# A change to a kernel

A Trainium2 kernel in Tile for eight cores. Each change is traced through the code before it is run; then its result is given, and at the end why.

## The inputs

From the reference program:

~~~python
D_MODEL = 2048
BATCH = 1
SEQ = 256
DEPTH = 1
S5_WIDTH = D_MODEL // 4
S5_GROUP = 16
S5_GROUPS = S5_WIDTH // S5_GROUP
S5_STATE = 64
LRU_WIDTH = 3 * D_MODEL // 4
LRU_HEADS = 12
LRU_HEAD_DIM = LRU_WIDTH // LRU_HEADS
CONV_WIDTH = 4
LRU_C = 8.0
IN_COLS = S5_WIDTH + 2 * LRU_WIDTH + 2 * D_MODEL
MOE_GROUPS = 4
EXPERTS_PER_GROUP = 8
N_EXPERTS = MOE_GROUPS * EXPERTS_PER_GROUP
TOP_K = 2
EXPERT_FF = D_MODEL // 8
NORM_EPS = 1e-6
kernel_name = 'hybrid_s5_rglru_hmoe_block'
~~~

The reference program's inputs, by name, type and shape, before any split over the cores:

~~~text
x: bfloat16 [1, 256, 2048]
norm_mix_w: bfloat16 [1, 2048]
w_in: bfloat16 [1, 2048, 7680]
b_gate: bfloat16 [1, 4096]
s5_lam_re: bfloat16 [1, 32, 64]
s5_lam_im: bfloat16 [1, 32, 64]
s5_log_step: bfloat16 [1, 32]
s5_b_re: bfloat16 [1, 32, 64, 16]
s5_b_im: bfloat16 [1, 32, 64, 16]
s5_c_re: bfloat16 [1, 32, 16, 64]
s5_c_im: bfloat16 [1, 32, 16, 64]
s5_d: bfloat16 [1, 512]
s5_w_glu: bfloat16 [1, 512, 512]
s5_b_glu: bfloat16 [1, 512]
lru_conv_w: bfloat16 [1, 4, 1536]
lru_conv_b: bfloat16 [1, 1536]
lru_w_a: bfloat16 [1, 12, 128, 128]
lru_b_a: bfloat16 [1, 1536]
lru_w_x: bfloat16 [1, 12, 128, 128]
lru_b_x: bfloat16 [1, 1536]
lru_lambda: bfloat16 [1, 1536]
w_proj_s5: bfloat16 [1, 512, 2048]
w_proj_lru: bfloat16 [1, 1536, 2048]
w_out: bfloat16 [1, 2048, 2048]
norm_ffn_w: bfloat16 [1, 2048]
w_router_group: bfloat16 [1, 2048, 4]
b_router_group: bfloat16 [1, 4]
w_router_expert: bfloat16 [1, 2048, 32]
b_router_expert: bfloat16 [1, 32]
w_e_gate: bfloat16 [1, 32, 2048, 256]
w_e_up: bfloat16 [1, 32, 2048, 256]
w_e_down: bfloat16 [1, 32, 256, 2048]
norm_final_w: bfloat16 [2048]
~~~

## The kernel

This version passes the check below. Parts that the changes do not touch are left out, as marked.

~~~python
import math
import concourse.bass as bass
from concourse import mybir
BF = mybir.dt.bfloat16
F32 = mybir.dt.float32
ACT = mybir.ActivationFunctionType
ALU = mybir.AluOpType
AX = mybir.AxisListType
# ... lines 9 to 15 stand in the diff
def input_shard_spec():
    return {
        "s5_lam_re": (None, ALL8, None),
# ... lines 19 to 36 left out
def kernel(tc, ins, outs):
    nc = tc.nc
    V, S, P, T = nc.vector, nc.scalar, nc.gpsimd, nc.tensor
    pid = nc.sync.partition_id()
    vpid = nc.vector.partition_id()
    head0 = nc.sync.snap(pid + pid // 2)
    headu = nc.sync.snap(pid // 2 * 3 + pid % 2 * 2)
# ... lines 44 to 49 stand in the diff
        tc.sbuf_pool(name="wts", bufs=1) as wp,
        tc.sbuf_pool(name="cst", bufs=1) as cp,
        tc.sbuf_pool(name="act", bufs=1) as ap,
        tc.sbuf_pool(name="rot", bufs=1) as rp,
        tc.psum_pool(name="ps", bufs=8) as pp,
    ):
        n_ps = [0]
        def ps(shape, dt=F32):
            n_ps[0] += 1
            return pp.tile(shape, dt, tag="ps", name=f"ps{n_ps[0]}")
        def gather(dst, src, pattern, sizes=None):
            with tc.collective(replica_groups=RG, shared_outs=[dst], sems=1) as cc:
                (r,) = cc.sems
                n = cc.remote_dma_broadcast_einops(dst, src, remote_sem=r, repeat=pattern, sizes=sizes)
                cc.wait_inc(r, n, acquire=[dst])
        def after(dma, other, why):
            tc.add_manual_dep(dma.ins, other.ins.name, mybir.DependencyInfo(mybir.DependencyClass.Sync, mybir.DependencyReason.DATA), reason=why)
        warm = cp.tile([128, 4], F32, name="warm")
        V.memset(warm[:], 0.5)
        S.activation(out=warm[:, 1:2], in_=warm[:, 0:1], func=ACT.Exp)
        zz = cp.tile([128, 512], BF, name="zz")
        V.memset(zz[:], 0.0)
        pw = cp.tile([128, 2], F32, name="pw")
        V.memset(pw[:, 0:1], -0.5)
        V.memset(pw[:, 1:2], 0.5)
        idf = cp.tile([128, 128], F32, name="idf")
        P.memset(idf[:], 0.0)
        P.affine_select(out=idf[:], in_=idf[:], pattern=[[-1, 128]], compare_op=ALU.not_equal, fill=1.0, base=0, channel_multiplier=1)
        idb = cp.tile([128, 128], BF, name="idb")
        P.tensor_copy(out=idb[:], in_=idf[:])
        x_sb = ap.tile([128, 2, 2048], BF, tag="C", name="x_sb")
# ... lines 81 to 90 left out
        itt = ap.tile([128, 256], F32, tag="yt", name="itt")
# ... lines 92 to 103 left out
        nc.sync.dma_start(out=wx, in_=w_in[:, :, bass.ds(head0 * 128 + 512, 256)])
        wu = wp.tile([128, 16, 64], BF, name="wu")
        nc.sync.dma_start(out=wu[:], in_=w_in[:, :, bass.ds(pid * 64, 64)])
        wax = cp.tile([128, 2, 2, 128], BF, name="wax")
        for i, nm in enumerate(("lru_w_a", "lru_w_x")):
            nc.sync.dma_start(out=wax[:, i], in_=ins[nm][0, bass.ds(head0, 2)].rearrange("h i j -> i h j"))
        lcw = cp.tile([128, 2, 4], BF, name="lcw")
        for k in range(4):
            nc.sync.dma_start(out=lcw[:, :, k], in_=ins["lru_conv_w"][0, k, bass.ds(head0 * 128, 256)].rearrange("(h p) -> p h", p=128))
# ... lines 113 to 115 left out
        for i, hd in enumerate((headu, heads)):
            nc.sync.dma_start(out=wy[:, :, 128 * i : 128 * i + 128], in_=w_in[:, :, bass.ds(hd * 128 + 2048, 128)])
# ... lines 118 to 120 left out
        for i in range(2):
            nc.sync.dma_start(
                out=bg[:, i, :], in_=ins["b_gate"][0, bass.ds(pid * 256 + 2048 * i, 256)].rearrange("(m p) -> p m", p=128)
            )
        for i in range(2):
            nc.sync.dma_start(out=wgt[:, i], in_=w_in[:, :, bass.ds(pid * 256 + 3584 + 2048 * i, 256)])
        wps = wp.tile([128, 4, 256], BF, name="wps")
# ... lines 128 to 134 stand in the diff
        wr = cp.tile([128, 2, 36], BF, name="wr")
        nc.sync.dma_start(out=wr[:, :, 0:4], in_=ins["w_router_group"][0].rearrange("(m p) e -> p m e", p=128))
        nc.sync.dma_start(out=wr[:, :, 4:36], in_=ins["w_router_expert"][0].rearrange("(m p) e -> p m e", p=128))
        nfr = cp.tile([128, 2], BF, name="nfr")
        nc.sync.dma_start(out=nfr[:], in_=ins["norm_ffn_w"][0, bass.ds(pid * 256, 256)].rearrange("(m p) -> p m", p=128))
        nfb = cp.tile([128, 256], BF, name="nfb")
        nc.sync.dma_start(out=nfb[:], in_=ins["norm_ffn_w"][0:1, bass.ds(pid * 256, 256)].to_broadcast([128, 256]))
        brt = cp.tile([128, 36], BF, name="brt")
        nc.sync.dma_start(out=brt[:, 0:4], in_=ins["b_router_group"][0:1, :].to_broadcast([128, 4]))
        nc.sync.dma_start(out=brt[:, 4:36], in_=ins["b_router_expert"][0:1, :].to_broadcast([128, 32]))
        wf4 = cp.tile([4, 512], BF, name="wf4")
        nc.sync.dma_start(out=wf4[:], in_=ins["norm_final_w"].rearrange("(j c) -> j c", j=4))
        wg = wp.tile([128, 4, 2, 16, 256], BF, name="wg")
        wd = wp.tile([128, 4, 2, 2048], BF, tag="w32", name="wd")
        chunks = []
        for e in range(4):
            for i, nm in enumerate(("w_e_gate", "w_e_up")):
                chunks.append((wg[:, e, i], ins[nm][0, e].rearrange("(p k) f -> p k f", k=16)))
        for e in range(4):
            chunks.append((wd[:, e], ins["w_e_down"][0, e].rearrange("(f p) d -> p f d", p=128)))
# ... lines 155 to 167 left out
        for _ in range(6):
            T.matmul(wps0[:], lhsT=idb[:], rhs=zz[:], start=True, stop=True)
        ssq = cp.tile([128, 2], F32, name="ssq")
        junk = ap.tile([128, 2048], BF, tag="B", name="junk")
        S.activation(out=junk[:], in_=x_sb[:, 0, :], func=ACT.Square, accum_out=ssq[:, 0:1])
        prm = cp.tile([128, 24, 2], F32, name="prm")
        (LR, LI, STP, EM, TH, RR, AB, SN, CS, NR, NI, DEN, CR, CI, T1, T2) = (prm[:, i, :] for i in range(16))
        V.tensor_copy(out=prm[:, 0:2, :], in_=lam[:])
# ... lines 176 to 178 left out
        V.tensor_tensor(out=TH, in0=LI, in1=STP, op=ALU.mult)
        V.tensor_tensor(out=EM, in0=LR, in1=STP, op=ALU.mult)
        nwf = cp.tile([128, 16], F32, name="nwf")
        V.tensor_copy(out=nwf[:], in_=nw[:])
# ... lines 183 to 185 left out
        V.tensor_scalar(out=an1[:, 1], in0=TH, scalar1=1.0 / TWO_PI, scalar2=MAGIC, op0=ALU.mult, op1=ALU.add)
        V.tensor_scalar(out=an1[:, 1], in0=an1[:, 1], scalar1=MAGIC, scalar2=None, op0=ALU.subtract)
        V.scalar_tensor_tensor(out=an1[:, 0], in0=an1[:, 1], scalar=-TWO_PI, in1=TH, op0=ALU.mult, op1=ALU.add)
        V.tensor_scalar(out=an1[:, 0], in0=an1[:, 0], scalar1=math.pi, scalar2=-math.pi, op0=ALU.min, op1=ALU.max)
        V.scalar_tensor_tensor(out=an1[:, 1], in0=an1[:, 0], scalar=-1.0, in1=an1[:, 0], op0=ALU.mult, op1=ALU.max)
        ang = ap.tile([128, 2, 256], F32, tag="t5", name="ang")
# ... lines 192 to 194 left out
        P.tensor_scalar(out=nrd[:], in0=ang[:], scalar1=1.0 / TWO_PI, scalar2=MAGIC, op0=ALU.mult, op1=ALU.add)
        P.tensor_scalar(out=nrd[:], in0=nrd[:], scalar1=-MAGIC, scalar2=-TWO_PI, op0=ALU.add, op1=ALU.mult)
        P.tensor_tensor(out=ang[:], in0=nrd[:], in1=ang[:], op=ALU.add)
        sn = ap.tile([128, 2, 256], F32, tag="sn", name="sn")
        cs = ap.tile([128, 2, 256], F32, tag="cs", name="cs")
        xl = ap.tile([128, 2, 259], F32, tag="xl", name="xl")
        P.memset(xl[:, :, 0:3], 0.0)
        xh = ap.tile([128, 2, 16, 256], BF, tag="A", name="xh")
        xts = [ps([128, 4, 2, 128], BF) for _ in range(4)]
        for k4 in range(4):
# ... lines 205 to 283 left out
        dg = ap.tile([128, 2, 128], F32, tag="t7", name="dg")
# ... lines 285 to 301 left out
        V.tensor_copy(out=rbc[:].rearrange("p (a t) -> p t a", t=2), in_=rps[:])
# ... lines 303 to 305 left out
        V.tensor_scalar(out=ang[:], in0=ang[:], scalar1=math.pi, scalar2=-math.pi, op0=ALU.min, op1=ALU.max)
        V.scalar_tensor_tensor(out=nrd[:], in0=ang[:], scalar=-1.0, in1=ang[:], op0=ALU.mult, op1=ALU.max)
        S.activation(out=sn[:], in_=ang[:], func=ACT.Sin)
        S.activation(out=cs[:], in_=nrd[:], func=ACT.Sin, scale=-1.0, bias=hpi[:])
        S.activation(out=sp[:, 3], in_=sp[:, 2], func=ACT.Ln)
        S.activation(out=warm[:, 2:3], in_=warm[:, 0:1], func=ACT.Tanh)
        P.tensor_scalar(out=sp[:, 4], in0=sp[:, 2], scalar1=-1.0, scalar2=None, op0=ALU.add)
        V.tensor_scalar(out=sp[:, 5], in0=sp[:, 4], scalar1=0.0, scalar2=None, op0=ALU.is_equal)
        P.tensor_tensor(out=sp[:, 4], in0=sp[:, 4], in1=sp[:, 5], op=ALU.add)
        V.reciprocal(out=sp[:, 4], in_=sp[:, 4])
        P.tensor_tensor(out=sp[:, 3], in0=sp[:, 3], in1=sp[:, 4], op=ALU.mult)
        P.tensor_tensor(out=sp[:, 3], in0=sp[:, 3], in1=sp[:, 5], op=ALU.add)
        P.tensor_tensor(out=sp[:, 3], in0=sp[:, 3], in1=sp[:, 1], op=ALU.mult)
        V.tensor_scalar(out=sp[:, 6], in0=sp[:, 6], scalar1=0.0, scalar2=None, op0=ALU.max)
        P.tensor_tensor(out=sp[:, 3], in0=sp[:, 3], in1=sp[:, 6], op=ALU.add)
        n4sp = cp.tile([128, 2], F32, name="n4sp")
        P.tensor_scalar(out=n4sp[:], in0=sp[:, 3], scalar1=-4.0, scalar2=None, op0=ALU.mult)
        hbg = cp.tile([128, 2, 2], F32, name="hbg")
        P.tensor_scalar(out=hbg[:], in0=bg[:], scalar1=0.5, scalar2=None, op0=ALU.mult)
        lcf = cp.tile([128, 2, 4], F32, name="lcf")
        V.tensor_copy(out=lcf[:], in_=lcw[:])
        V.tensor_copy(out=lpf[:, 1:4], in_=lpar[:, 1:4])
        lhb = cp.tile([128, 2, 2], F32, name="lhb")
        P.tensor_scalar(out=lhb[:], in0=lpf[:, 1:3, :], scalar1=0.5, scalar2=None, op0=ALU.mult)
# ... lines 330 to 339 left out
        for i in range(2):
            T.transpose(cps[:, i, :], cdb[:, i].rearrange("q j p -> q (j p)"), idf[0:64, 0:64])
        hbp = ps([64, 1])
        T.matmul(hbp[:], lhsT=dp[:].rearrange("p a q -> p (a q)"), rhs=dgf[:, 1:2], start=True, stop=True)
        uts = ap.tile([128, 2, 64], F32, tag="y1", name="uts")
        S.activation(out=uts[:], in_=utp[:], func=ACT.Copy)
        ups = ps([64, 256])
# ... lines 347 to 349 left out
        onb = cp.tile([128, 128], BF, name="onb")
        P.memset(onb[:], 1.0)
        upb = cp.tile([128, 128], BF, name="upb")
        P.memset(upb[:], 1.0)
        P.affine_select(out=upb[:], in_=upb[:], pattern=[[1, 128]], compare_op=ALU.is_gt, fill=0.0, base=0, channel_multiplier=-1)
        grp = cp.tile([128, 128], F32, name="grp")
        P.tensor_copy(out=grp[:], in_=idf[:])
        for d in (-96, -64, -32, 32, 64, 96):
            P.affine_select(out=grp[:], in_=grp[:], pattern=[[-1, 128]], compare_op=ALU.not_equal, fill=1.0, base=d, channel_multiplier=1)
        jsel = cp.tile([4, 128], BF, name="jsel")
        P.memset(jsel[:], 1.0)
        P.affine_select(out=jsel[:], in_=jsel[:], pattern=[[1, 128]], compare_op=ALU.is_ge, fill=0.0, base=0, channel_multiplier=-32)
        P.affine_select(out=jsel[:], in_=jsel[:], pattern=[[-1, 128]], compare_op=ALU.is_ge, fill=0.0, base=31, channel_multiplier=32)
        ngb = cp.tile([128, 128], BF, name="ngb")
# ... lines 364 to 373 stand in the diff
                for h in range(2):
                    rhs = xh[:, h, k, :] if m == 0 else xh[:, h, k, bass.ds(todd * 128, 128)]
                    T.matmul(yps2[m][:], lhsT=wy[:, k, 128 * m : 128 * m + 128], rhs=rhs, start=(k == 0 and h == 0), stop=(k == 15 and h == 1))
        cv = ap.tile([128, 2, 256], F32, name="cv")
        cvh = ap.tile([128, 2, 2, 256], BF, tag="u1", name="cvh")
        u = ap.tile([64, 256], F32, name="u")
        def conv(m):
            V.tensor_scalar(out=cv[:, m], in0=xl[:, m, 0:256], scalar1=lcf[:, m, 0:1], scalar2=lpf[:, 3, m : m + 1], op0=ALU.mult, op1=ALU.add)
            for k in range(1, 4):
                V.scalar_tensor_tensor(out=cv[:, m], in0=xl[:, m, k : k + 256], scalar=lcf[:, m, k : k + 1], in1=cv[:, m], op0=ALU.mult, op1=ALU.add)
            S.activation(out=cvh[:, 0, m], in_=cv[:, m], func=ACT.Copy)
        ymm(0, 0, 4)
        for t in range(2):
            T.transpose(ups[:, 128 * t : 128 * t + 128], uts[:, t, :], idf[:])
        ymm(0, 4, 12)
        brp = ps([128, 2, 256])
        bip = ps([128, 2, 256])
        V.tensor_copy(out=bdT[:], in_=bps[:])
        V.tensor_copy(out=hbgl[:], in_=hbp[:])
        conv(0)
        V.tensor_tensor(out=u[:], in0=ups[:], in1=rbc[0:64, :], op=ALU.mult)
        V.tensor_tensor(out=cvh[:, 1, 0], in0=cv[:, 0], in1=cvh[:, 0, 0], op=ALU.subtract)
# ... lines 396 to 399 left out
        V.tensor_tensor(out=cvh[:, 1, 1], in0=cv[:, 1], in1=cvh[:, 0, 1], op=ALU.subtract)
# ... lines 401 to 408 left out
        thr = ap.tile([128, 2, 256], F32, tag="t5", name="thr")
        thi = ap.tile([128, 2, 256], F32, tag="t6", name="thi")
        la = ap.tile([128, 2, 256], F32, tag="u3", name="la")
        lq = ap.tile([128, 2, 256], F32, tag="u2", name="lq")
# ... lines 413 to 417 left out
        S.activation(out=thr[:], in_=la[:], func=ACT.Square)
        C_, S_ = cs[:], sn[:]
        mm4 = ap.tile([128, 4, 2, 256], F32, tag="TT", name="mm4")
        m1, m2, m3, m4 = (mm4[:, i] for i in range(4))
        V.tensor_tensor(out=m1, in0=brp[:], in1=C_, op=ALU.mult)
        V.tensor_tensor(out=m2, in0=bip[:], in1=S_, op=ALU.mult)
        P.tensor_tensor(out=m1, in0=m1, in1=m2, op=ALU.add)
        V.tensor_tensor(out=m3, in0=bip[:], in1=C_, op=ALU.mult)
        V.tensor_tensor(out=m4, in0=brp[:], in1=S_, op=ALU.mult)
        P.tensor_tensor(out=m3, in0=m3, in1=m4, op=ALU.subtract)
        zr = ap.tile([128, 2, 256], F32, tag="t7", name="zr")
# ... lines 429 to 435 left out
        S.activation(out=warm[:, 2:3], in_=warm[:, 0:1], func=ACT.Sqrt)
        V.scalar_tensor_tensor(out=lq[:], in0=thr[:], scalar=1.0, in1=lq[:], op0=ALU.add, op1=ALU.mult)
        S.activation(out=lq[:], in_=lq[:], func=ACT.Sqrt, scale=-1.0)
        S.activation(out=warm[:, 3:4], in_=warm[:, 0:1], func=ACT.Tanh)
        V.tensor_tensor(out=m1, in0=zr[:], in1=C_, op=ALU.mult)
        P.tensor_tensor(out=m2, in0=zi[:], in1=S_, op=ALU.mult)
        V.tensor_tensor(out=m3, in0=zr[:], in1=S_, op=ALU.mult)
        P.tensor_tensor(out=m4, in0=zi[:], in1=C_, op=ALU.mult)
# ... lines 444 to 453 left out
        V.scalar_tensor_tensor(out=thi[:], in0=thi[:], scalar=1.0, in1=cv[:], op0=ALU.add, op1=ALU.mult)
        V.tensor_tensor(out=m1, in0=m1, in1=m2, op=ALU.subtract)
        V.tensor_tensor(out=m3, in0=m3, in1=m4, op=ALU.add)
# ... lines 457 to 476 left out
        branch = tc.collective(replica_groups=RG, shared_outs=[ys[:], lall[0][:], lall[1][:], mall0[:]], sems=5)
        cc = branch.__enter__()
        def send(i, dst, src, pattern, sizes=None):
            n = cc.remote_dma_broadcast_einops(dst, src, remote_sem=cc.sems[i], repeat=pattern, sizes=sizes)
            cc.wait_inc(cc.sems[i], n, acquire=[dst])
# ... lines 482 to 490 left out
        yt = ap.tile([64, 256], F32, tag="yt", name="yt")
# ... lines 492 to 505 left out
        S.activation(out=yhl[:, 0, :], in_=y1[:], func=ACT.Copy)
        S.activation(out=ytm[:], in_=ytm[:], func=ACT.Tanh, scale=GK)
        V.tensor_tensor(out=yhl[:, 1, :], in0=y1[:], in1=yhl[:, 0, :], op=ALU.subtract)
        send(2, yall, yhl[:].rearrange("p h t -> p (h t)"), S5PAT, {"a": 4, "p": 16})
        V.scalar_tensor_tensor(out=yg[:], in0=ytm[:], scalar=1.0, in1=yv[:], op0=ALU.add, op1=ALU.mult)
        V.tensor_tensor(out=pk[:, 0:256], in0=cvf[:, bass.ds(odd * 256, 256)], in1=yg[:, 0:256], op=ALU.mult)
        V.tensor_tensor(out=pk[:, 256:384], in0=cvf[:, bass.ds(256 - odd * 128, 128)], in1=yg[:, 256:384], op=ALU.mult)
        S.activation(out=lhl[:, 0], in_=pk[:], func=ACT.Copy)
        V.tensor_tensor(out=lhl[:, 1], in0=pk[:], in1=lhl[:, 0], op=ALU.subtract)
        for h in range(2):
            send(h, lall[h][:], lhl[:, h], "R p f -> S p R f")
# ... lines 517 to 521 left out
        gps = ps([64, 256])
# ... lines 523 to 525 left out
                    gps[:], lhsT=wglp[:, a].rearrange("p b q -> p (b q)"), rhs=yall[:, a, 256 * h : 256 * h + 256],
                    start=(a == 0 and h == 0), stop=(a == 3 and h == 1),
                )
# ... lines 529 to 535 stand in the diff
        send(3, s5a, s5o[:].rearrange("p h t -> p (h t)"), S5PAT, {"a": 4, "p": 16})
        mall = [mall0, ap.tile([128, 8, 2, 256], BF, tag="A", name="mall1")]
        b5 = [ps([128, 256]) for _ in range(2)]
        bl = [ps([128, 256]) for _ in range(2)]
        def b5_mm(m):
            c = slice(128 * m, 128 * m + 128)
# ... lines 542 to 544 left out
        def bl_mm(m, h):
            c = slice(128 * m, 128 * m + 128)
# ... lines 547 to 558 left out
        mhl = ap.tile([128, 2, 2, 256], BF, tag="u3", name="mhl")
        for m in range(2):
# ... lines 561 to 566 left out
            S.activation(out=mhl[:, m, 0], in_=mg[:, m], func=ACT.Copy, scale=0.125)
            lo = V.scalar_tensor_tensor(out=mhl[:, m, 1], in0=mg[:, m], scalar=0.125, in1=mhl[:, m, 0], op0=ALU.mult, op1=ALU.subtract)
            if m == 0:
                send(4, mall[m][:], mhl[:, m], "R p h f -> S p R h f")
                branch.__exit__(None, None, None)
                second = tc.collective(replica_groups=RG, shared_outs=[mall[1][:]], sems=2)
                cc = second.__enter__()
            else:
                for h in range(2):
                    send(h, mall[m][:, :, h], mhl[:, m, h], "R p f -> S p R f")
# ... lines 577 to 583 stand in the diff
        def wo_mm(m, t, hs_, first, last):
            for h in hs_:
                for r in range(8):
                    mm = T.matmul(
                        ops_[t][:], lhsT=mall[m][:, r, h, :].rearrange("p (a t) -> p t a", t=2)[:, t, :], rhs=wo[:, 2 * r + m, :],
# ... lines 589 to 591 left out
        for t in range(2):
            wo_mm(0, t, (0, 1), True, False)
        for t in range(2):
# ... lines 595 to 602 stand in the diff
        jk2 = ap.tile([128, 256], F32, tag="y1", name="jk2")
        nfrf = cp.tile([128, 2], F32, name="nfrf")
        V.tensor_copy(out=nfrf[:], in_=nfr[:])
        wrf = cp.tile([128, 2, 36], F32, name="wrf")
        V.tensor_copy(out=wrf[:], in_=wr[:])
        x2n = ap.tile([128, 2, 2, 128], F32, tag="t7", name="x2n")
        x2ts = [ps([128, 2, 128]) for _ in range(2)]
        lps = ps([128, 2, 36])
        for t in range(2):
            V.tensor_tensor(out=x2[:, t], in0=ops_[t][:], in1=xc[:, t], op=ALU.add)
            S.activation(out=jk2[:], in_=x2[:, t, :], func=ACT.Square, accum_out=rpt[:, t, 36:37])
            for m in range(2):
                T.transpose(x2ts[t][:, m, :], x2[:, t, 128 * m : 128 * m + 128], idf[:])
# ... lines 616 to 621 left out
        x2w = ap.tile([128, 2, 256], BF, tag="y0", name="x2w")
        V.tensor_tensor(out=x2w[:], in0=x2[:], in1=nfb[:].unsqueeze(1).to_broadcast([128, 2, 256]), op=ALU.mult)
        S.activation(out=x2b[:], in_=x2[:], func=ACT.Copy)
# ... lines 625 to 869 stand in the diff
~~~

## The check

Each version is built for the chip and then run in the instruction-level simulator with its race detector on. The run must end, and the outputs must be finite and agree with the reference within bounds. A version can fail by a data race, a semaphore race, a deadlock, NaN or inf, wrong values, a read of memory that it has not written, or a refusal by the build. The simulator fills memory that was never written with NaN and refuses most reads of bytes that still belong to an earlier tile. Tile gives a tile its slot at its first write; tiles of one tag take their slots in the order in which the code first writes them, while other ready work may be reordered; a deadlock over slots is found when the kernel is built.

## Change 1, to the kernel above

~~~diff
--- before.py
+++ after.py
@@ -9,7 +9,7 @@
 ALL8 = ("core_a", "core_b", "hbm")
 RG = [list(range(8))]
 EPS = 1e-6
-CAP = 32
+CAP = 64
 GK = math.sqrt(2.0 / math.pi)
 MAGIC = 12582912.0
 TWO_PI = 2.0 * math.pi
@@ -44,6 +44,7 @@
     heads = nc.sync.snap(pid // 2 * 3 + 1)
     tpid = nc.tensor.partition_id()
     todd = nc.tensor.snap(tpid % 2)
+    te4 = nc.tensor.snap(tpid * 4)
     gpid = nc.gpsimd.partition_id()
     ghead0 = nc.gpsimd.snap(gpid + gpid // 2)
     with (
@@ -128,7 +129,7 @@
         nc.sync.dma_start(out=wps[:], in_=ins["w_proj_s5"][0].rearrange("(p a) c -> p a c", a=4))
         wpl = wp.tile([128, 12, 256], BF, name="wpl")
         nc.sync.dma_start(out=wpl[:], in_=ins["w_proj_lru"][0].rearrange("(h p) c -> p h c", p=128))
-        wo = wp.tile([128, 16, 256], BF, name="wo")
+        wo = wp.tile([128, 16, 256], BF, tag="wo", name="wo")
         nc.sync.dma_start(out=wo[:], in_=ins["w_out"][0].rearrange("(k p) c -> p k c", p=128))
         xc = ap.tile([128, 2, 256], BF, name="xcols")
         nc.sync.dma_start(out=xc[:], in_=xv[:, :, bass.ds(pid * 256, 256)])
@@ -364,10 +365,6 @@
         P.tensor_scalar(out=ngb[:], in0=idf[:], scalar1=-1024.0, scalar2=None, op0=ALU.mult)
         it = cp.tile([128, CAP], F32, name="it")
         P.iota(it[:], pattern=[[1, CAP]], base=-1024, channel_multiplier=0, allow_small_or_imprecise_dtypes=True)
-        esel = cp.tile([128, 4], F32, name="esel")
-        P.memset(esel[:], 1.0)
-        P.affine_select(out=esel[:], in_=esel[:], pattern=[[-32, 4]], compare_op=ALU.is_ge, fill=0.0, base=0, channel_multiplier=1)
-        P.affine_select(out=esel[:], in_=esel[:], pattern=[[32, 4]], compare_op=ALU.is_ge, fill=0.0, base=31, channel_multiplier=-1)
         yps2 = [ps([128, 256]), ps([128, 128])]
         def ymm(m, k0, k1):
             for k in range(k0, k1):
@@ -529,7 +526,7 @@
         g11 = gate_mm(1, 1)
         S.activation(out=yt[:], in_=gps[:], func=ACT.Tanh, scale=0.25, bias=hbgl[:])
         V.scalar_tensor_tensor(out=y1[:], in0=yt[:], scalar=1.0, in1=y1[:], op0=ALU.add, op1=ALU.mult)
-        s5o = ap.tile([64, 2, 256], BF, name="s5o")
+        s5o = ap.tile([64, 2, 256], BF, tag="u1", name="s5o")
         S.activation(out=s5o[:, 0, :], in_=y1[:], func=ACT.Copy)
         load_chunks(2, V.tensor_tensor(out=s5o[:, 1, :], in0=y1[:], in1=s5o[:, 0, :], op=ALU.subtract))
         gate_act(1, 1, g11)
@@ -577,7 +574,8 @@
                 second.__exit__(None, None, None)
         x2a = ap.tile([128, 2, 8, 256], BF, tag="C", name="x2a")
         rall = ap.tile([128, 8, 74], F32, tag="t8", name="rall")
-        third = tc.collective(replica_groups=RG, shared_outs=[x2a[:], rall[:]], sems=2)
+        redx = ap.tile([128, 2, 256], BF, tag="L1", name="redx")
+        third = tc.collective(replica_groups=RG, shared_outs=[x2a[:], rall[:], redx[:]], sems=3)
         cc = third.__enter__()
         load_chunks(2, lo)
         ops_ = [ps([128, 256]) for _ in range(2)]
@@ -595,8 +593,6 @@
             wo_mm(1, t, (0,), False, False)
         for t in range(2):
             wo_mm(1, t, (1,), False, True)
-        xpart = ap.tile([128, 2, 2048], BF, tag="TT", name="xpart")
-        P.memset(xpart[:], 0.0)
         x2 = ap.tile([128, 2, 256], F32, tag="xl", name="x2")
         x2b = ap.tile([128, 2, 256], BF, tag="yhl", name="x2b")
         rpt = ap.tile([128, 2, 37], F32, name="rpt")
@@ -625,245 +621,245 @@
         S.activation(out=warm[:, 1:2], in_=warm[:, 0:1], func=ACT.Sqrt)
         send(0, rall[:], rpt[:].rearrange("p t c -> p (t c)"), "R p f -> S p R f")
         send(1, x2a[:], x2w[:], "R p t c -> S p t R c")
+        n = cc.remote_dma_broadcast_einops(redx[:], x2b[:], remote_sem=cc.sems[2], rearrange="R (S q) t c -> S (R q) t c", sizes={"q": 16})
+        cc.wait_inc(cc.sems[2], n, acquire=[redx[:]])
         third.__exit__(None, None, None)
-        V.tensor_copy(out=xpart[:, :, bass.ds(vpid * 256, 256)], in_=x2b[:])
         wfp = ps([128, 512])
         T.matmul(wfp[:], lhsT=jsel[:], rhs=wf4[:], start=True, stop=True)
         wfs = ap.tile([128, 512], F32, tag="t6", name="wfs")
         S.activation(out=wfs[:], in_=wfp[:], func=ACT.Copy)
         wps1 = ps([128, 512])
-        for _ in range(20):
+        for _ in range(16):
             T.matmul(wps1[:], lhsT=idb[:], rhs=zz[:], start=True, stop=True)
+        rt = cp.tile([128, 2, 32], BF, name="rt")
+        rx = cp.tile([128, 8, 2, 32], BF, name="rx")
+        P.memset(rt[:], 0.0)
+        P.memset(rx[:], 0.0)
+        for t in range(2):
+            P.tensor_copy(out=rx[:, :, t].rearrange("p r (q i) -> p r q i", i=2)[:, :, :, t], in_=idf[:].rearrange("p (r q) -> p r q", r=8))
+            for r in range(8):
+                o = rt[:, t].rearrange("p (q i) -> p q i", i=2)[:, :, t]
+                P.tensor_tensor(out=o, in0=o, in1=idf[:, 16 * r : 16 * r + 16], op=ALU.add)
         rs = ap.tile([128, 2, 37], F32, name="rs")
         rsum = V.tensor_reduce(out=rs[:].rearrange("p t c -> p (t c)"), in_=rall[:].rearrange("p r c -> p c r"), axis=AX.X, op=ALU.add)
         load_chunks(12 - n_ch[0], rsum)
+        rq = cp.tile([128, 2], F32, name="rq")
         r2 = cp.tile([128, 2], F32, name="r2")
-        V.tensor_scalar(out=r2[:], in0=rs[:, :, 36], scalar1=1.0 / 2048, scalar2=EPS, op0=ALU.mult, op1=ALU.add)
-        S.activation(out=r2[:], in_=r2[:], func=ACT.Sqrt)
-        V.reciprocal(out=r2[:], in_=r2[:])
+        V.tensor_scalar(out=rq[:], in0=rs[:, :, 36], scalar1=1.0 / 2048, scalar2=EPS, op0=ALU.mult, op1=ALU.add)
+        S.activation(out=rq[:], in_=rq[:], func=ACT.Sqrt)
+        S.activation(out=warm[:, 3:4], in_=warm[:, 0:1], func=ACT.Exp)
         lg = ap.tile([128, 2, 36], F32, name="lg")
         for t in range(2):
-            V.scalar_tensor_tensor(out=lg[:, t, :], in0=rs[:, t, 0:36], scalar=r2[:, t : t + 1], in1=brt[:], op0=ALU.mult, op1=ALU.add)
+            V.scalar_tensor_tensor(out=lg[:, t, :], in0=brt[:], scalar=rq[:, t : t + 1], in1=rs[:, t, 0:36], op0=ALU.mult, op1=ALU.add)
         sm = ap.tile([128, 12, 2], F32, name="smr")
         gm = ap.tile([128, 2, 4], F32, name="gm")
         ge = ap.tile([128, 2, 4], F32, name="ge")
+        em = ap.tile([128, 2, 32], F32, name="em")
+        k1 = ap.tile([128, 2, 4], F32, name="k1")
+        top = ap.tile([128, 2, 8], F32, name="top")
+        kb = ap.tile([128, 2, 32], BF, name="kb")
         BIG = 1.0e30
         V.tensor_reduce(out=sm[:, 0], in_=lg[:, :, 0:4], axis=AX.X, op=ALU.max)
-        V.tensor_tensor(out=ge[:], in0=lg[:, :, 0:4], in1=sm[:, 0].unsqueeze(2).to_broadcast([128, 2, 4]), op=ALU.subtract)
-        V.tensor_scalar(out=gm[:], in0=ge[:], scalar1=0.0, scalar2=-BIG, op0=ALU.is_lt, op1=ALU.mult)
-        S.activation(out=ge[:], in_=ge[:], func=ACT.Exp)
-        em = ap.tile([128, 2, 32], F32, name="em")
-        V.tensor_tensor(
-            out=em[:].rearrange("p t (g e) -> p t g e", g=4), in0=lg[:, :, 4:36].rearrange("p t (g e) -> p t g e", g=4),
-            in1=gm[:].unsqueeze(3).to_broadcast([128, 2, 4, 8]), op=ALU.add,
-        )
-        k1 = ap.tile([128, 2, 32], F32, name="k1")
-        em2 = ap.tile([128, 2, 32], F32, name="em2")
-        V.tensor_reduce(out=sm[:, 2], in_=em[:], axis=AX.X, op=ALU.max)
-        V.tensor_tensor(out=k1[:], in0=em[:], in1=sm[:, 2].unsqueeze(2).to_broadcast([128, 2, 32]), op=ALU.is_equal)
-        V.scalar_tensor_tensor(out=em2[:], in0=k1[:], scalar=-BIG, in1=em[:], op0=ALU.mult, op1=ALU.add)
-        V.tensor_reduce(out=sm[:, 3], in_=em2[:], axis=AX.X, op=ALU.max)
-        kb = ap.tile([128, 2, 32], BF, name="kb")
-        V.tensor_tensor(out=kb[:], in0=em[:], in1=sm[:, 3].unsqueeze(2).to_broadcast([128, 2, 32]), op=ALU.is_ge)
+        V.tensor_tensor(out=gm[:], in0=lg[:, :, 0:4], in1=sm[:, 0].unsqueeze(2).to_broadcast([128, 2, 4]), op=ALU.is_lt)
+        for t in range(2):
+            V.scalar_tensor_tensor(
+                out=em[:, t].rearrange("p (g e) -> p g e", g=4), in0=gm[:, t].unsqueeze(2).to_broadcast([128, 4, 8]), scalar=-BIG,
+                in1=lg[:, t, 4:36].rearrange("p (g e) -> p g e", g=4), op0=ALU.mult, op1=ALU.add,
+            )
+        for t in range(2):
+            V.max(out=top[:, t], in_=em[:, t])
+        V.tensor_tensor(out=kb[:], in0=em[:], in1=top[:, :, 1:2].to_broadcast([128, 2, 32]), op=ALU.is_ge)
+        V.reciprocal(out=r2[:], in_=rq[:])
+        pos = ps([128, 2, 4])
+        kbo = [kb[:, t, bass.ds(te4, 4)] for t in range(2)]
+        T.matmul(pos[:, 0, :], lhsT=upb[:], rhs=kbo[0], start=True, stop=False)
+        T.matmul(pos[:, 0, :], lhsT=ngb[:], rhs=kbo[0], start=False, stop=True)
+        T.matmul(pos[:, 1, :], lhsT=upb[:], rhs=kbo[1], start=True, stop=False)
+        T.matmul(pos[:, 1, :], lhsT=ngb[:], rhs=kbo[1], start=False, stop=False)
+        T.matmul(pos[:, 1, :], lhsT=onb[:], rhs=kbo[0], start=False, stop=True)
+        sel = ap.tile([128, 2, 4, CAP], BF, tag="u1", name="sel")
+        selg = ap.tile([128, 2, 4, CAP], BF, tag="u2", name="selg")
+        selw = ap.tile([128, 2, 4, CAP], BF, tag="u3", name="selw")
+        def select(where):
+            for t in range(2):
+                V.tensor_tensor(
+                    out=sel[:, t], in0=it[:].unsqueeze(1).to_broadcast([128, 4, CAP]),
+                    in1=where[:, t].unsqueeze(2).to_broadcast([128, 4, CAP]), op=ALU.is_equal,
+                )
+                V.tensor_scalar(out=selg[:, t], in0=sel[:, t], scalar1=r2[:, t : t + 1], scalar2=None, op0=ALU.mult)
+        select(pos)
+        hx = ap.tile([128, 8192], BF, tag="A", name="hx")
+        hs = hx[:, 0:4096].rearrange("p (k s) -> p k s", k=16)
+        x2v = x2a[:].rearrange("p t r (q k) -> p t k (r q)", k=16)
+        swT = ap.tile([128, 2, 2, 128], BF, tag="yt", name="swT")
+        ae = ap.tile([128, 4, 2, CAP], BF, tag="y0", name="ae")
+        ysb = ap.tile([128, 2, 2048], BF, tag="B", name="ysb")
+        mk = ap.tile([128, 2, 4], F32, name="mk")
         mkb = ap.tile([128, 2, 4], BF, name="mkb")
-        V.tensor_copy(out=mkb[:], in_=kb[:, :, bass.ds(vpid * 4, 4)])
-        pos = ps([128, 2, 4])
-        T.matmul(pos[:, 0, :], lhsT=upb[:], rhs=mkb[:, 0, :], start=True, stop=False)
-        T.matmul(pos[:, 0, :], lhsT=ngb[:], rhs=mkb[:, 0, :], start=False, stop=True)
-        T.matmul(pos[:, 1, :], lhsT=upb[:], rhs=mkb[:, 1, :], start=True, stop=False)
-        T.matmul(pos[:, 1, :], lhsT=ngb[:], rhs=mkb[:, 1, :], start=False, stop=False)
-        T.matmul(pos[:, 1, :], lhsT=onb[:], rhs=mkb[:, 0, :], start=False, stop=True)
-        x2v = x2a[:].rearrange("p t r (q k) -> p t k (r q)", k=16)
-        sel = ap.tile([128, 2, 4, CAP], BF, tag="u1", name="sel")
-        xtr = ap.tile([128, 3, 2, 128], BF, tag="xl", name="xtr")
-        swT2, aes2, aeT2 = xtr[:, 0], xtr[:, 1], xtr[:, 2]
-        cps2 = ps([128, 32])
-        for t in range(2):
-            T.matmul(cps2[:], lhsT=onb[:], rhs=kb[:, t, :], start=(t == 0), stop=(t == 1))
+        cw4 = ap.tile([128, 2, 4], F32, name="cw4")
+        posb = ap.tile([128, 2, 4], F32, name="posb")
         cnt = cp.tile([128, 2], F32, name="cnt")
         cni = cp.tile([128, 1], mybir.dt.int32, name="cni")
-        posb = cp.tile([128, 8], F32, name="posb")
-        swT = ap.tile([128, 2, 128], BF, tag="yt", name="swT")[:]
-        hs = ap.tile([128, 16, 128], BF, tag="A", name="hs")
-        aes = ap.tile([128, 2, 128], BF, tag="u3", name="aes")[:]
-        aeT = ap.tile([128, 2, 128], BF, tag="u2", name="aeT")[:]
-        ys2 = ap.tile([128, 2, 2048], BF, tag="B", name="ys2")
-        ysb, ysb2 = ys2[:, 0], ys2[:, 1]
-        mk = ap.tile([128, 2, 4], F32, name="mk")
-        cw4 = ap.tile([128, 2, 4], F32, name="cw4")
-        sc = ap.tile([128, 2, 10], BF, name="sc")
-        ssl = cp.tile([128, 8], F32, name="ssl")
-        cwm = cp.tile([128, 8], F32, name="cwm")
-        def select(where):
-            V.tensor_tensor(
-                out=sel[:].rearrange("p t e s -> p (t e) s"), in0=it[:].unsqueeze(1).to_broadcast([128, 8, CAP]),
-                in1=where.unsqueeze(2).to_broadcast([128, 8, CAP]), op=ALU.is_equal,
-            )
+        cntp = ps([128, 32])
         def expert_inputs():
-            for k4 in range(4):
-                hp = ps([128, 4, 128])
-                for kk in range(4):
+            for k2 in range(8):
+                hp = ps([128, 2, 4 * CAP])
+                for kk in range(2):
                     for t in range(2):
-                        T.matmul(hp[:, kk], lhsT=x2v[:, t, 4 * k4 + kk], rhs=sel[:, t].rearrange("p e s -> p (e s)"), start=(t == 0), stop=(t == 1))
-                if k4 % 2 == 0:
-                    S.activation(out=hs[:, 4 * k4 : 4 * k4 + 4], in_=hp[:], func=ACT.Copy)
+                        T.matmul(hp[:, kk], lhsT=x2v[:, t, 2 * k2 + kk], rhs=selg[:, t].rearrange("p e s -> p (e s)"), start=(t == 0), stop=(t == 1))
+                if k2 % 2 == 0:
+                    S.activation(out=hs[:, 2 * k2 : 2 * k2 + 2], in_=hp[:], func=ACT.Copy)
                 else:
-                    V.tensor_copy(out=hs[:, 4 * k4 : 4 * k4 + 4], in_=hp[:])
-        def slot_transpose(swT):
-            swp = ps([128, 2, 128], BF)
+                    V.tensor_copy(out=hs[:, 2 * k2 : 2 * k2 + 2], in_=hp[:])
+        def slot_weights():
             for t in range(2):
-                T.transpose(swp[:, t, :], sel[:, t].rearrange("p e s -> p (e s)"), idb[:])
-            S.activation(out=swT, in_=swp[:], func=ACT.Copy)
-        def slot_scalars():
-            ssp = ps([128, 10])
+                V.tensor_tensor(out=selw[:, t], in0=sel[:, t], in1=cw4[:, t].unsqueeze(2).to_broadcast([128, 4, CAP]), op=ALU.mult)
+        def slot_transpose():
+            swp = ps([128, 2, 2, 128], BF)
             for t in range(2):
-                T.matmul(ssp[:], lhsT=sel[:, t].rearrange("p e s -> p (e s)"), rhs=sc[:, t, :], start=(t == 0), stop=(t == 1))
-            V.tensor_copy(out=ssl[:, 0:2], in_=ssp[:, 0:2])
-            V.tensor_tensor(
-                out=cwm[:].rearrange("p (h e) -> p h e", h=2), in0=ssp[:, 2:10].rearrange("p (h e) -> p h e", h=2),
-                in1=esel[:].unsqueeze(1).to_broadcast([128, 2, 4]), op=ALU.mult,
-            )
-            V.tensor_reduce(out=ssl[:, 4:5], in_=cwm[:], axis=AX.X, op=ALU.add)
-            V.scalar_tensor_tensor(out=ssl[:, 2:3], in0=ssl[:, 0:1], scalar=ssl[:, 1:2], in1=pw[:, 1:2], op0=ALU.add, op1=ALU.mult)
-            V.tensor_tensor(out=ssl[:, 3:4], in0=ssl[:, 2:3], in1=ssl[:, 2:3], op=ALU.mult)
-            V.scalar_tensor_tensor(out=ssl[:, 3:4], in0=ssl[:, 3:4], scalar=2.0, in1=ssl[:, 4:5], op0=ALU.mult, op1=ALU.mult)
-        def up_mm(f):
-            gu = ps([128, 2, 128])
-            for k in range(16):
-                for e in range(4):
-                    q = slice(CAP * e, CAP * e + CAP)
-                    T.matmul(gu[q], lhsT=hs[:, k, q], rhs=wg[:, e, :, k, 128 * f : 128 * f + 128], start=(k == 0), stop=(k == 15))
-            return gu
-        def up_act(f, gu, aes):
-            ta = rp.tile([128, 128], F32, name="ta")
-            S.activation(out=ta[:], in_=gu[:, 0], func=ACT.Tanh, scale=ssl[:, 2:3])
+                for pr in range(2):
+                    T.transpose(swp[:, t, pr, :], selw[:, t, 2 * pr : 2 * pr + 2, :].rearrange("p e s -> p (e s)"), idb[:])
+            V.tensor_copy(out=swT[:], in_=swp[:])
+        def expert_up(e):
+            gu = ps([128, 2, 2, CAP])
+            for i in range(2):
+                for f in range(2):
+                    for k in range(16):
+                        T.matmul(
+                            gu[:, i, f, :], lhsT=wg[:, e, i, k, 128 * f : 128 * f + 128], rhs=hs[:, k, CAP * e : CAP * e + CAP],
+                            start=(k == 0), stop=(k == 15),
+                        )
+            ta = rp.tile([128, 2, CAP], F32, name="ta")
+            S.activation(out=ta[:], in_=gu[:, 0], func=ACT.Tanh, scale=0.5)
             V.scalar_tensor_tensor(out=ta[:], in0=ta[:], scalar=1.0, in1=gu[:, 0], op0=ALU.add, op1=ALU.mult)
-            V.scalar_tensor_tensor(out=aes[:, f], in0=ta[:], scalar=ssl[:, 3:4], in1=gu[:, 1], op0=ALU.mult, op1=ALU.mult)
-        def act_transpose(f, aes, aeT):
-            atp = ps([128, 128], BF)
-            T.transpose(atp[:], aes[:, f], idb[:])
-            S.activation(out=aeT[:, f], in_=atp[:], func=ACT.Copy)
-        def down_mm(dp_, j, f, aeT):
-            for e in range(4):
-                q = slice(CAP * e, CAP * e + CAP)
-                T.matmul(dp_[q], lhsT=aeT[:, f, q], rhs=wd[:, e, f, 512 * j : 512 * j + 512], start=(f == 0), stop=(f == 1))
-        def down_copy(dp_, j, ysb):
-            if j % 2 == 0:
-                S.activation(out=ysb[:, 512 * j : 512 * j + 512], in_=dp_[:], func=ACT.Copy)
-            else:
-                V.tensor_copy(out=ysb[:, 512 * j : 512 * j + 512], in_=dp_[:])
-        def scatter(j, dst, swT, ysb):
-            c = slice(512 * j, 512 * j + 512)
+            V.scalar_tensor_tensor(out=ae[:, e], in0=ta[:], scalar=0.5, in1=gu[:, 1], op0=ALU.mult, op1=ALU.mult)
+        def expert_down(j):
+            for pr in range(2):
+                dp_ = ps([128, 512])
+                for f in range(2):
+                    for e2 in range(2):
+                        e = 2 * pr + e2
+                        T.matmul(
+                            dp_[64 * e2 : 64 * e2 + 64, :], lhsT=ae[:, e, f, :], rhs=wd[:, e, f, 512 * j : 512 * j + 512],
+                            start=(f == 0), stop=(f == 1),
+                        )
+                if pr == 0:
+                    S.activation(out=ysb[:, pr, 512 * j : 512 * j + 512], in_=dp_[:], func=ACT.Copy)
+                else:
+                    V.tensor_copy(out=ysb[:, pr, 512 * j : 512 * j + 512], in_=dp_[:])
+        def scatter(j, put):
             for t in range(2):
                 op = ps([128, 512])
-                pe = t == 1
-                if pe:
-                    T.matmul(op[:], lhsT=idb[:], rhs=xpart[:, t, c], start=True, stop=False)
-                T.matmul(op[:], lhsT=swT[:, t, :], rhs=ysb[:, c], start=not pe, stop=True)
-                if pe:
-                    S.activation(out=dst[:, t, c], in_=op[:], func=ACT.Copy)
-                else:
-                    V.tensor_tensor(out=dst[:, t, c], in0=op[:], in1=xpart[:, t, c], op=ALU.add)
-        select(pos[:].rearrange("p t e -> p (t e)"))
+                c = slice(512 * j, 512 * j + 512)
+                for pr in range(2):
+                    T.matmul(op[:], lhsT=swT[:, t, pr, :], rhs=ysb[:, pr, c], start=(pr == 0), stop=(pr == 1))
+                put(t, c, op)
         expert_inputs()
-        slot_transpose(swT)
-        V.tensor_tensor(out=sm[:, 4], in0=sm[:, 3], in1=sm[:, 2], op=ALU.subtract)
+        for t in range(2):
+            T.matmul(cntp[:], lhsT=onb[:], rhs=kb[:, t, :], start=(t == 0), stop=(t == 1))
+        expert_up(0)
+        pid4 = vpid * 4
+        V.tensor_copy(out=mkb[:], in_=kb[:, :, bass.ds(pid4, 4)])
+        V.tensor_tensor(out=k1[:], in0=em[:, :, bass.ds(pid4, 4)], in1=top[:, :, 0:1].to_broadcast([128, 2, 4]), op=ALU.is_equal)
+        V.tensor_tensor(out=ge[:], in0=lg[:, :, 0:4], in1=sm[:, 0].unsqueeze(2).to_broadcast([128, 2, 4]), op=ALU.subtract)
+        V.tensor_tensor(out=ge[:], in0=ge[:], in1=r2[:].unsqueeze(2).to_broadcast([128, 2, 4]), op=ALU.mult)
+        V.tensor_tensor(out=sm[:, 4], in0=top[:, :, 1], in1=top[:, :, 0], op=ALU.subtract)
+        V.tensor_tensor(out=sm[:, 4], in0=sm[:, 4], in1=r2[:], op=ALU.mult)
+        S.activation(out=ge[:], in_=ge[:], func=ACT.Exp)
         S.activation(out=sm[:, 5], in_=sm[:, 4], func=ACT.Exp)
         V.tensor_reduce(out=sm[:, 1], in_=ge[:], axis=AX.X, op=ALU.add)
-        V.tensor_copy(out=mk[:], in_=k1[:, :, bass.ds(vpid * 4, 4)])
         V.tensor_scalar(out=sm[:, 6], in0=sm[:, 5], scalar1=1.0, scalar2=None, op0=ALU.add)
         V.tensor_tensor(out=sm[:, 6], in0=sm[:, 6], in1=sm[:, 1], op=ALU.mult)
         V.reciprocal(out=sm[:, 7], in_=sm[:, 6])
         V.tensor_tensor(out=sm[:, 8], in0=sm[:, 7], in1=sm[:, 5], op=ALU.mult)
         V.tensor_tensor(out=sm[:, 9], in0=sm[:, 7], in1=sm[:, 8], op=ALU.subtract)
         V.tensor_tensor(out=cw4[:], in0=mkb[:], in1=sm[:, 8].unsqueeze(2).to_broadcast([128, 2, 4]), op=ALU.mult)
-        V.tensor_tensor(out=mk[:], in0=mk[:], in1=sm[:, 9].unsqueeze(2).to_broadcast([128, 2, 4]), op=ALU.mult)
+        V.tensor_tensor(out=mk[:], in0=k1[:], in1=sm[:, 9].unsqueeze(2).to_broadcast([128, 2, 4]), op=ALU.mult)
         V.tensor_tensor(out=cw4[:], in0=cw4[:], in1=mk[:], op=ALU.add)
-        V.tensor_copy(out=sc[:, :, 0], in_=r2[:])
-        V.tensor_tensor(out=sc[:, :, 1], in0=r2[:], in1=sc[:, :, 0], op=ALU.subtract)
-        V.tensor_copy(out=sc[:, :, 2:6], in_=cw4[:])
-        V.tensor_tensor(out=sc[:, :, 6:10], in0=cw4[:], in1=sc[:, :, 2:6], op=ALU.subtract)
-        gu0 = up_mm(0)
-        slot_scalars()
-        V.tensor_copy(out=posb[:], in_=pos[:].rearrange("p t e -> p (t e)"))
-        V.tensor_reduce(out=cnt[:, 0:1], in_=cps2[:], axis=AX.X, op=ALU.max)
-        V.tensor_scalar(out=cnt[:, 1:2], in0=cnt[:, 0:1], scalar1=1.0 / CAP, scalar2=-16.75 / CAP, op0=ALU.mult, op1=ALU.add)
+        slot_weights()
+        expert_up(1)
+        V.tensor_copy(out=posb[:], in_=pos[:])
+        V.tensor_reduce(out=cnt[:, 0:1], in_=cntp[:], axis=AX.X, op=ALU.max)
+        V.tensor_scalar(out=cnt[:, 1:2], in0=cnt[:, 0:1], scalar1=1.0 / CAP, scalar2=-(CAP / 2 + 0.75) / CAP, op0=ALU.mult, op1=ALU.add)
         V.tensor_scalar(out=cnt[:, 1:2], in0=cnt[:, 1:2], scalar1=MAGIC, scalar2=MAGIC, op0=ALU.add, op1=ALU.subtract)
         V.tensor_scalar(out=cni[:], in0=cnt[:, 1:2], scalar1=0.0, scalar2=None, op0=ALU.max)
-        rounds = nc.values_load(cni[0:1, 0:1], min_val=0, max_val=7)
-        up_act(0, gu0, aes)
-        up_act(1, up_mm(1), aes)
+        expert_up(2)
+        slot_transpose()
+        expert_up(3)
+        prt = ap.tile([128, 2, 2048], BF, tag="TT", name="prt")
+        redt = wp.tile([128, 4, 2, 512], BF, tag="wo", name="redt")
+        fq = ap.tile([128, 512], F32, tag="t5", name="fq")
+        fs = cp.tile([128, 1], F32, name="fs")
+        def put_part(t, c, op):
+            if t == 1:
+                S.activation(out=prt[:, t, c], in_=op[:], func=ACT.Copy)
+            else:
+                V.tensor_copy(out=prt[:, t, c], in_=op[:])
+        expert_down(0)
+        for j in range(4):
+            if j < 3:
+                expert_down(j + 1)
+            scatter(j, put_part)
+        def exchange(dst, src):
+            with tc.collective(replica_groups=RG, shared_outs=[dst], sems=4) as cc:
+                for j in range(4):
+                    n = cc.remote_dma_broadcast_einops(
+                        dst[:, j], src[:, :, 512 * j : 512 * j + 512], remote_sem=cc.sems[j], rearrange="R (S q) t c -> S (R q) t c", sizes={"q": 16},
+                    )
+                    cc.wait_inc(cc.sems[j], n, acquire=[dst[:, j]])
+        exchange(redt[:], prt[:])
+        fps = ps([128, 512])
+        for i in range(4):
+            for j in range(4):
+                c, t = i // 2, i % 2
+                T.matmul(
+                    fps[32 * j : 32 * j + 32, 256 * c : 256 * c + 256], lhsT=rx[:, 2 * j + c, t], rhs=redx[:, t, :],
+                    start=(i == 0), stop=False, skip_group_check=True,
+                )
         def extra_round():
             V.tensor_scalar(out=it[:], in0=it[:], scalar1=float(CAP), scalar2=None, op0=ALU.add)
-            select(posb[:])
+            select(posb)
             expert_inputs()
-            slot_transpose(swT2)
-            gx = up_mm(0)
-            slot_scalars()
-            up_act(0, gx, aes2)
-            up_act(1, up_mm(1), aes2)
-            act_transpose(0, aes2, aeT2)
-            act_transpose(1, aes2, aeT2)
-            dx = [ps([128, 512]) for _ in range(4)]
+            slot_weights()
+            slot_transpose()
+            for e in range(4):
+                expert_up(e)
+            def put_extra(t, c, op):
+                V.tensor_tensor(out=xpart[:, t, c], in0=op[:], in1=xpart[:, t, c], op=ALU.add)
             for j in range(4):
-                for f in range(2):
-                    down_mm(dx[j], j, f, aeT2)
-                down_copy(dx[j], j, ysb2)
-                if j:
-                    scatter(j - 1, xpart, swT2, ysb2)
-            scatter(3, xpart, swT2, ysb2)
+                expert_down(j)
+                scatter(j, put_extra)
+        rounds = nc.values_load(cni[0:1, 0:1], min_val=0, max_val=3)
+        red2 = hx[:, 4096:8192].rearrange("p (j t c) -> p j t c", j=4, t=2)
         with tc.If(rounds > 0):
-            extra_round()
-            with tc.If(rounds > 1):
-                with tc.For_i(1, rounds):
-                    extra_round()
-        prt = ap.tile([128, 4096], BF, tag="A", name="prt")
-        part = prt[:].rearrange("p (t d) -> p t d", t=2)
-        redt = ap.tile([128, 8, 512], BF, tag="C", name="redt")
-        fq = ap.tile([128, 512], F32, tag="t5", name="fq")
-        fs = cp.tile([128, 1], F32, name="fs")
-        act_transpose(0, aes, aeT)
-        dps = [ps([128, 512]) for _ in range(4)]
+            xpart = ap.tile([128, 2, 2048], BF, tag="TT", name="xpart")
+            P.memset(xpart[:], 0.0)
+            with tc.For_i(0, rounds):
+                extra_round()
+            exchange(red2, xpart[:])
+            V.tensor_tensor(out=redt[:], in0=redt[:], in1=red2, op=ALU.add)
+        S.activation(out=warm[:, 1:2], in_=warm[:, 0:1], func=ACT.Sqrt)
         for j in range(4):
-            down_mm(dps[j], j, 0, aeT)
-        act_transpose(1, aes, aeT)
-        for j in range(4):
-            down_mm(dps[j], j, 1, aeT)
-            down_copy(dps[j], j, ysb)
-            if j:
-                scatter(j - 1, part, swT, ysb)
-        scatter(3, part, swT, ysb)
-        fps = ps([128, 512])
-        S.activation(out=warm[:, 1:2], in_=warm[:, 0:1], func=ACT.Sqrt)
-        with tc.collective(replica_groups=RG, shared_outs=[redt[:]], sems=4) as cc:
-            for j in range(4):
-                dst = redt[32 * j : 32 * j + 32]
-                n = cc.remote_dma_broadcast_einops(
-                    dst, part[:, :, 512 * j : 512 * j + 512], remote_sem=cc.sems[j], rearrange="R (S q) t c -> S (q t) R c", sizes={"q": 16},
-                )
-                cc.wait_inc(cc.sems[j], n, acquire=[dst])
-        for h in range(2):
-            b = slice(64 * h, 64 * h + 64)
-            for r in range(8):
-                k = slice(0, 64 * h + 64)
-                T.matmul(fps[b, :], lhsT=idb[k, b], rhs=redt[k, r, :], start=(r == 0), stop=(r == 7))
-            S.activation(out=fq[b, :], in_=fps[b, :], func=ACT.Square, accum_out=fs[b, :])
+            b = slice(32 * j, 32 * j + 32)
+            for t in range(2):
+                T.matmul(fps[b, :], lhsT=rt[:, t], rhs=redt[:, j, t], start=False, stop=(t == 1), skip_group_check=True)
+        S.activation(out=fq[:], in_=fps[:], func=ACT.Square, accum_out=fs[:])
         tot = ps([128, 1])
         T.matmul(tot[:], lhsT=grp[:], rhs=fs[:], start=True, stop=True)
         fr = cp.tile([128, 1], F32, name="fr")
         V.tensor_scalar(out=fr[:], in0=tot[:], scalar1=1.0 / 2048, scalar2=EPS, op0=ALU.mult, op1=ALU.add)
         S.activation(out=fr[:], in_=fr[:], func=ACT.Sqrt)
         V.reciprocal(out=fr[:], in_=fr[:])
-        fo = ap.tile([128, 512], BF, tag="t7", name="fo")
+        fo = ap.tile([128, 2, 256], BF, tag="t7", name="fo")
         fall = ap.tile([128, 2, 8, 256], BF, tag="B", name="fall")
         with tc.collective(replica_groups=RG, shared_outs=[fall[:]], sems=2) as cc:
             for h in range(2):
                 c = slice(256 * h, 256 * h + 256)
-                V.scalar_tensor_tensor(out=fo[:, c], in0=fps[:, c], scalar=fr[:], in1=wfs[:, c], op0=ALU.mult, op1=ALU.mult)
-                n = cc.remote_dma_broadcast_einops(fall[:, h], fo[:, c], remote_sem=cc.sems[h], repeat="R p f -> S p R f")
+                V.scalar_tensor_tensor(out=fo[:, h], in0=fps[:, c], scalar=fr[:], in1=wfs[:, c], op0=ALU.mult, op1=ALU.mult)
+                n = cc.remote_dma_broadcast_einops(fall[:, h], fo[:, h], remote_sem=cc.sems[h], repeat="R p f -> S p R f")
                 cc.wait_inc(cc.sems[h], n, acquire=[fall[:, h]])
-        ov = outs[0][0].rearrange("(s p) (j h c) -> j h p s c", p=32, j=4, h=2)
+        ov = outs[0][0].rearrange("(s p) (q h c) -> h q p s c", p=32, h=2, q=4)
         for h in range(2):
-            for j in range(4):
-                (nc.sync if j % 2 == 0 else nc.scalar).dma_start(out=ov[j, h], in_=fall[32 * j : 32 * j + 32, h])
+            for q in range(4):
+                (nc.sync if q % 2 == 0 else nc.scalar).dma_start(out=ov[h, q], in_=fall[32 * q : 32 * q + 32, h])
         order.__exit__(None, None, None)
~~~

### Trace

1. Hunks in order.
   - CAP goes 32→64 (resizes `it`).
   - `te4` is new, on the tensor queue.
   - `wo` gets tag "wo".
   - `esel` goes.
   - `s5o` gets tag "u1".
   - `redx` (tag "L1") joins `third`, now `sems=3`.
   - `xpart` leaves its early place.
   - The tail is rewritten: third broadcast, `rt`/`rx`, scaled logits, `V.max`, 64-slot experts, `prt`/`redt`/`red2`, `exchange`, `fps` in four quadrants, an extra-round `If` holding a collective, new `fo`/`ov`.

2. `redx` routing. "R (S q) t c -> S (R q) t c" with q=16 sends rank R's partition 16S+q to core S at 16R+q. All 128 partitions are filled, R=0..7. The source `x2b` is written whole by `S.activation(out=x2b[:]...)`. Semaphore indices 0, 1, 2 match `sems=3`, each with one send and one wait. If lall[1] holds "L1", its readers are `bl_mm`, which feed `mg` before `third`. The lines giving "L1" are left out; `redx` takes 1 KiB.

3. Selection matrices. `rx[:, :, t]` viewed (q i) at i=t gets `idf` viewed (r q), so rx[16r+q, r, t, 2q+t]=1. `rt` adds eight identity blocks, so rt[16r+q, t, 2q+t]=1. Both are memset first, on GpSimd, with no PSUM operand. Entries are 0 or 1, exact in bf16.

4. `fps` flags. Is a column half started without a clear? For j=0:
   - i=0 (c=0, t=0) has start=True and clears the bits of the whole 2 KiB bank on partitions 0–31.
   - i=1 adds into columns 0–255.
   - i=2 (c=1, t=0) has start=False; its bits are clear, so it overwrites.
   - i=3 adds.

   The Trainium skill (PSUM page) states exactly this: a clear over bank × written quadrants, overwrite where the bit is clear, no bits shared across quadrants. For j=3 the quadrant is 96–127. Could i=2 run before i=0? Both need `redx`, `rx` and the same slot, and they are issued in order; the PE completes matmuls in program order. The later `rt` matmuls cover all 512 columns and overlap both halves, so they follow and add. Closed by `start=(i == 0)` with i outermost.

5. `fps` contents. Row 2q+t of quadrant j, columns 256c onward, gets redx[16(2j+c)+q, t, :], which is model column 512j+256c. The `rt` pass adds the sum over R of redt[16R+q, j, t, :], the same columns 512j. `wfs` is laid out by `jsel` as chunk j on partitions 32j..32j+31. `grp` sums partitions equal mod 32. `ov` "(s p) (q h c) -> h q p s c" gives [32, 8, 256], as `fall[32*q..., h]` is. All agree.

6. Logits. `lg = brt*rq + rs` is rq times the old logit; rq>0, so order and ties hold. `ge` and `sm[:, 4]` are multiplied by `r2` before Exp. Masking uses gm·(−1e30)+lg. `V.max` yields eight sorted values into `top[:, t]`, 8 wide; index 1 is the second. k1 is now [128,2,4], matching the slice of `em`. `r2` is written by `V.reciprocal` before `select(pos)`.

7. `kbo` is a moving operand at a register offset, 28+4=32 at core 7, inside 32. The existing `todd * 128` operand has the same form. `pos` has two groups in one bank; t=0 finishes before t=1's start, so the clear costs nothing.

8. CAP=64. sel is [128,2,4,64] bf16, 1 KiB in u1, where `cvh` needed 2 KiB. Unselected tokens have pos≥0 against `it` in −1024..−961, so no match. hp [128,2,256] fp32 is 2 KiB, one bank. At kk=1, start clears bits of a finished group.

   Rounds: count 64 gives 1−0.512=0.488→0; 65 gives 0.504→1; 256 gives 3.488→3, equal to `max_val=3`.

9. Experts. gu is 1 KiB, each 16-step group ending before the next start. lhsT is [128,128], rhs [128,64]. ae has ff on partitions, matching wd's "(f p)". `dp_` halves occupy partitions 0–63 and 64–127, different quadrants, so interleaved starts do not meet. ysb row 64·e2+s matches swT's "(e s)" for each pr. Empty slots give zeros throughout, not NaN.

   `selg` rounds r2 to bf16 and `selw` rounds the combine weight; each rounding is at most about 0.4%. Is that outside the bound? The activations and partials are bf16 already, so probably not, though the bound is not printed.

10. Slots. hx 16 KiB in "A" equals xh (2·16·256·2). redt 8 KiB equals wo. prt 8 KiB equals mm4 in "TT". ysb and fall are 8 KiB in "B", the size of the old `ys2`. ae 1 KiB fits y0 (x2w); swT 1 KiB fits yt. cst grows by about 1.2 KiB (rx 1 KiB, rt 128 B, it 128 B), while act loses s5o's own 1 KiB and the larger k1 and em2. No sum is needed.

11. Slot cycles. `redt` waits for `wo_mm`, long done. `xpart` follows `prt`, whose last readers are the sends of the first `exchange`, before the `If`. `fall` follows `ysb`. s5o follows `cvh`; left-out users of u1 cannot be checked. Of the eight PSUM slots, pos and cntp are held until after `expert_up(1)`, with gu and hp beside them; `fps` alone spans the `If`. No cycle appears.

12. Conditional collective. Could cores disagree about entering `exchange(red2, ...)`? `cntp` counts all 32 experts from `kb`, and every core computes `kb` from the same `rall` in the same r order, so `rounds` is equal on all eight. red2 is hx[:, 4096:8192], apart from hs at 0:4096, and `redt + red2` follows the wait. Whether the builder takes a collective within an `If` is not shown by any printed line.

13. First `exchange`: four sems, one per j. `dst[:, j]` is [128,2,512] and src is the same after regrouping. prt chunks are written by ScalarE (t=1) and VectorE (t=0) on disjoint bytes. The `rt` matmuls read redt after the counts of its `wait_inc` calls and after the `If`'s possible add.

14. Removed names. `esel`, `ssl`, `sc`, `cwm` and `aeT` have no remaining printed reader. `posb` is written before the `If` that reads it, `cw4` before `slot_weights`, and `pid4` is defined before use. `sm` columns are written before they are read.

15. Weighing. No printed line yields a fault. The riskiest new access is the start=False write to `fps` columns 256–511, closed by the bank-wide clear at i=0. Remaining doubt lies with the collective in the `If`, the hidden users of "L1" and "u1", and bf16 rounding of r2. The forecast is a pass.

Verdict before the run: it passes the check (chance of passing: 73 in 100).

### Result

The version deadlocked.

~~~text
concourse.bass_interp.DeadlockException: Deadlock detected!
Tile ps69_1762 (needed by I-1742, BassTileConditionalBlock from kernel.py::834) is waiting for a slot of tag 'ps' of pool 'ps' (bufs=8); only 1 of that tag's slots is held (by ps68_1711), but this control-flow block can't start until as many are free as its body uses.
If the tiles on a line above must be live at the same time, raise bufs= for their tag or give some of them another tag.
Core 0, ins I-2185, InstActivation from kernel.py::841 deadlocked waiting for instruction I-1742, BassTileConditionalBlock from kernel.py::834 to start in instruction I-2185
Core 0, ins I-2186, InstMatmult from kernel.py::845 deadlocked waiting for instruction I-2184, InstTensorTensor from kernel.py::840 to complete in instruction I-2186
Core 0, ins I-2186, InstMatmult from kernel.py::845 deadlocked waiting for instruction I-1742, BassTileConditionalBlock from kernel.py::834 to start in instruction I-2186
Core 0, ins I-2187, InstMatmult from kernel.py::845 deadlocked waiting for instruction I-2184, InstTensorTensor from kernel.py::840 to complete in instruction I-2187
Core 0, ins I-2187, InstMatmult from kernel.py::845 deadlocked waiting for instruction I-2186, InstMatmult from kernel.py::845 to start in instruction I-2187
Core 0, ins I-2188, InstMatmult from kernel.py::845 deadlocked waiting for instruction I-2187, InstMatmult from kernel.py::845 to start in instruction I-2188
Core 0, ins I-2189, InstMatmult from kernel.py::845 deadlocked wait
~~~

## Trying a fix

The message names ps68_1711 as the one held `ps` slot and ps69_1762 as the tile that the block at line 834, `with tc.If(rounds > 0):`, needs. The last PSUM tile made before `extra_round` is `fps`. Its `rx` matmuls write it before the block, and the `rt` matmuls at 845, after the block, still write it. The body makes eight `hp` tiles, then `swp`, `gu`, `dp_` and `op`, so it asks for all 8 slots; 7 are free. The matmuls at 845 wait for the block, and the block waits for their tile. The change set this off by opening `fps` before the `If`. The repair here leaves no PSUM tile live across it. The eight banks leave none for another pool, so `fps` and its `rx` loop move behind the block. The message is cut at its last line.

~~~diff
--- before.py
+++ after.py
@@ -809,12 +809,4 @@
                     cc.wait_inc(cc.sems[j], n, acquire=[dst[:, j]])
         exchange(redt[:], prt[:])
-        fps = ps([128, 512])
-        for i in range(4):
-            for j in range(4):
-                c, t = i // 2, i % 2
-                T.matmul(
-                    fps[32 * j : 32 * j + 32, 256 * c : 256 * c + 256], lhsT=rx[:, 2 * j + c, t], rhs=redx[:, t, :],
-                    start=(i == 0), stop=False, skip_group_check=True,
-                )
         def extra_round():
             V.tensor_scalar(out=it[:], in0=it[:], scalar1=float(CAP), scalar2=None, op0=ALU.add)
@@ -839,4 +831,12 @@
             exchange(red2, xpart[:])
             V.tensor_tensor(out=redt[:], in0=redt[:], in1=red2, op=ALU.add)
+        fps = ps([128, 512])
+        for i in range(4):
+            for j in range(4):
+                c, t = i // 2, i % 2
+                T.matmul(
+                    fps[32 * j : 32 * j + 32, 256 * c : 256 * c + 256], lhsT=rx[:, 2 * j + c, t], rhs=redx[:, t, :],
+                    start=(i == 0), stop=False, skip_group_check=True,
+                )
         S.activation(out=warm[:, 1:2], in_=warm[:, 0:1], func=ACT.Sqrt)
         for j in range(4):
~~~

With `fps` first written after the block, the body can have all 8 `ps` slots: the message lists no other holder, and `pos` and `cntp` are read out before it. The order of the `rx` and `rt` matmuls, the flags and the sums stay the same, and no space is added. The first fault may have hidden another one: the collective inside the `If`, or `xpart` taking the "TT" slot of `prt` there. That is the main doubt, and a pass remains likelier. Chance of passing: 73 in 100.

The patched version passed the check.

The run confirms that the block can start once `fps` is first written behind it, and that no second fault stood behind this one for the check. It does not show the `rx` matmuls' new place to be the only cure, and the patched version was not run on a chip. The patch cures the fault for the check. It gives up the chance for the `rx` matmuls to run before the `If`, while the first `exchange` is in flight. The rest of the change stays.

## Why change 1 failed

The rule that decides the case is in the message: a control-flow block "can't start until as many are free as its body uses". The need is counted at the block's entry, against the tiles that stay live across it. Before the change, `fps = ps([128, 512])` stood after the `If`, and `posb` had copied `pos`, so no printed PSUM tile had to stay live across the block.

On a chip. The build stops while the instructions are being ordered, so no program exists and nothing reaches a chip.

The trace in hindsight. Step 11 went wrong. It stated "`fps` alone spans the `If`. No cycle appears", which is the decisive fact followed by the wrong conclusion. It never counted the `ps` calls of `extra_round()`, which are 8+1+4+8+8 = 29 and share the tag's 8 slots, or asked how many slots the block needs before it starts. The old code's placing of `fps` after the `If` was a further sign.

Step 15's "No printed line yields a fault" was therefore false too. It ranked the flag write on `fps` as the riskiest access, though the lifetime of that tile was the fault. Step 12's doubt about a collective inside the `If` did not materialise: the patched version keeps `exchange(red2, xpart[:])` there and passes.

Step 10 holds for the tiles it names, and the patched version keeps these SBUF tiles.

To carry over. When a change makes a tile live across a Tile `If` or loop whose body allocates from the same tag, count the slots the whole block needs at entry plus the ones held across it against `bufs`.
